# A change to a kernel

A Trainium2 kernel in Tile. Each change is traced through the code before it is run; then its result is given, and at the end why.

## The inputs

From the reference program:

~~~python
D_MODEL = 1024
BATCH = 1
SEQ = 1024
DEPTH = 1
N_META = 16
BLOCK = 128
PAD_FRONT = BLOCK - N_META
NORM_EPS = 1e-6
NEG = -1e30
SSD_HEADDIM = 64
SSD_HEADS = 16
SSD_INNER = SSD_HEADS * SSD_HEADDIM
SSD_GROUPS = 2
SSD_STATE = 128
SSD_CONV = 4
SSD_CONV_DIM = SSD_INNER + 2 * SSD_GROUPS * SSD_STATE
ATT_HEADS = 8
ATT_HEAD_DIM = 64
ATT_QK = ATT_HEADS * 2 * ATT_HEAD_DIM
ATT_V = ATT_HEADS * 2 * ATT_HEAD_DIM
D_FF = ((8 * D_MODEL // 3 + 255) // 256) * 256
SPLIT_SIZES = [SSD_INNER,
               SSD_CONV_DIM,
               SSD_HEADS,
               ATT_QK, ATT_QK, ATT_V,
               2 * D_MODEL]
IN_COLS = sum(SPLIT_SIZES)
SPLIT_POINTS = list(np.cumsum(SPLIT_SIZES)[:-1])
kernel_name = "hybrid_ssd_diffattn_gated_block"
_drawn_inputs = setup_inputs
def setup_inputs(seed: int = 0) -> dict:
    key = jax.random.key(seed)
    ks = jax.random.split(key, 24)
    f32 = jnp.float32
    nrm = lambda k, shp, s: jax.random.normal(k, shp, f32) * s
    dt0 = jnp.exp(jax.random.uniform(ks[9], (DEPTH, SSD_HEADS), f32)
                  * (math.log(0.1) - math.log(0.001)) + math.log(0.001))
    return {
        "x": nrm(ks[0], (BATCH, SEQ, D_MODEL), 1.0),
        "meta_tokens": nrm(ks[1], (N_META, D_MODEL), 1.0),
        "norm_mix_g": 1.0 + nrm(ks[2], (DEPTH, D_MODEL), 0.02),
        "w_in": nrm(ks[3], (DEPTH, D_MODEL, IN_COLS), D_MODEL ** -0.5),
        "gate_bias": nrm(ks[4], (DEPTH, 2 * D_MODEL), 0.01),
        "conv_w": nrm(ks[5], (DEPTH, SSD_CONV_DIM, SSD_CONV), SSD_CONV ** -0.5),
        "conv_b": nrm(ks[6], (DEPTH, SSD_CONV_DIM), 0.01),
        "dt_bias": dt0 + jnp.log(-jnp.expm1(-dt0)),
        "a_log": jnp.log(jax.random.uniform(ks[7], (DEPTH, SSD_HEADS), f32, 1.0, 16.0)),
        "d_skip": 1.0 + nrm(ks[8], (DEPTH, SSD_HEADS), 0.1),
        "ssd_norm_g": 1.0 + nrm(ks[10], (DEPTH, SSD_INNER), 0.02),
        "lambda_q1": nrm(ks[11], (DEPTH, ATT_HEAD_DIM), 0.1),
        "lambda_k1": nrm(ks[12], (DEPTH, ATT_HEAD_DIM), 0.1),
        "lambda_q2": nrm(ks[13], (DEPTH, ATT_HEAD_DIM), 0.1),
        "lambda_k2": nrm(ks[14], (DEPTH, ATT_HEAD_DIM), 0.1),
        "subln_g": 1.0 + nrm(ks[15], (DEPTH, 2 * ATT_HEAD_DIM), 0.02),
        "w_ssd_branch": nrm(ks[16], (DEPTH, SSD_INNER, D_MODEL), SSD_INNER ** -0.5),
        "w_attn_branch": nrm(ks[17], (DEPTH, ATT_V, D_MODEL), ATT_V ** -0.5),
        "w_out": nrm(ks[18], (DEPTH, D_MODEL, D_MODEL), D_MODEL ** -0.5),
        "norm_ffn_g": 1.0 + nrm(ks[19], (DEPTH, D_MODEL), 0.02),
        "w_gate_ffn": nrm(ks[20], (DEPTH, D_MODEL, D_FF), D_MODEL ** -0.5),
        "w_up_ffn": nrm(ks[21], (DEPTH, D_MODEL, D_FF), D_MODEL ** -0.5),
        "w_down_ffn": nrm(ks[22], (DEPTH, D_FF, D_MODEL), D_FF ** -0.5),
        "norm_final_g": 1.0 + nrm(ks[23], (D_MODEL,), 0.02),
    }
def setup_inputs(seed=0):
    import zlib
    import numpy as np
    out = dict(_drawn_inputs(seed))
    spreads = {}
    factors = {'norm_mix_g': 2.734,
     'gate_bias': 8.0,
     'conv_b': 7.863,
     'ssd_norm_g': 59.685,
     'lambda_k2': 3.793,
     'subln_g': 71.462,
     'norm_ffn_g': 13.052,
     'norm_final_g': 24.397,
     'd_skip': 40.682}
    for name, (base, spread) in spreads.items():
        noise = np.random.default_rng([zlib.crc32(name.encode()), seed]).standard_normal(out[name].shape)
        drawn = base * np.exp(spread * noise) if base else spread * noise
        out[name] = __import__('jax').numpy.asarray(drawn.astype(out[name].dtype))
    for name, factor in factors.items():
        out[name] = (out[name] * factor).astype(out[name].dtype)
    return out
~~~

## The kernel

This version passes the check below. Parts that the changes do not touch are left out, as marked.

~~~python
import math
from contextlib import ExitStack
import concourse.bass as bass
import concourse.tile as tile
from concourse import mybir
from concourse.masks import make_identity
from concourse._compat import with_exitstack
F32 = mybir.dt.float32
F32R = mybir.dt.float32r
AF = mybir.ActivationFunctionType
ALU = mybir.AluOpType
AX = mybir.AxisListType
PSUM = bass.MemoryType.PSUM
DRAM = bass.MemoryType.DRAM
P = 128
D = 1024
SEQ = 1024
NM = 16
L = SEQ + NM
NK = D // P
NT = SEQ // P
NC = NT + 1
H = 16
HD = 64
AH = 8
FF = 2816
NF = FF // P
EPS = 1e-6
LAM_INIT = 0.8 - 0.6 * math.exp(-0.3 * 0)
C_Z, C_XBC, C_DT = 0, 1024, 2560
C_Q, C_K, C_V, C_G = 2576, 3600, 4624, 5648
NG1 = 11
SCB = 3
FILL_AT = (2, 4, 6)
ALL_CH = ((0, 346), (346, 346), (692, 348))
TOK_CH = ((NM, 512), (NM + 512, 512))
# ... lines 37 to 44 left out
):
# ... lines 46 to 48 left out
    cp = ctx.enter_context(tc.tile_pool(name="cp", bufs=1))
    st = ctx.enter_context(tc.tile_pool(name="st", bufs=1))
    pp = ctx.enter_context(tc.tile_pool(name="pp", bufs=1, space=PSUM))
    dp = ctx.enter_context(tc.tile_pool(name="dp", bufs=1, space=DRAM))
    seq = [0]
    def nm(s):
        seq[0] += 1
        return f"{s}_{seq[0]}"
    def psum(tag, bufs):
        return pp.tile([P, 512], F32, tag=tag, name=nm(tag), bufs=bufs)
    def ps_mm():
        return psum("mm", 2)
    def ps_sc():
        return psum("sc", SCB)
    def ps_tp():
        return psum("tp", 2)
    def ps_av():
        return psum("av", 4 - SCB)
    def dram(shape, name):
        return dp.tile(shape, F32, name=name, tag=name)
    def split_w(src, pool, nraw, nhi, nlo, shape):
        raw = (pool if nraw else st).tile(shape, F32, tag="raw", name=nm("raw"), bufs=nraw or 2)
        nc.sync.dma_start(raw, src)
        hi = pool.tile(shape, F32R, tag="whi", name=nm("whi"), bufs=nhi)
        nc.scalar.copy(hi, raw)
        lo = pool.tile(shape, F32R, tag="wlo", name=nm("wlo"), bufs=nlo)
        nc.gpsimd.tensor_tensor(out=lo, in0=raw, in1=hi.bitcast(F32), op=ALU.subtract)
        return hi, lo
    def load_w(w, c0):
        src = w[:, c0 : c0 + P].rearrange("(k p) c -> p k c", p=P)
        return split_w(src, st, 2, 2, 2, [P, NK, P])
    def load_kh(src, pool, eng=None):
        raw = st.tile([P, 4, 256], F32, tag="raw", name=nm("raw"), bufs=2)
        nc.sync.dma_start(raw, src.rearrange("(k p) c -> p k c", p=P))
        hi = pool.tile([P, 4, 256], F32R, tag="whi", name=nm("whi"), bufs=2)
        nc.scalar.copy(hi, raw)
        lo = pool.tile([P, 4, 256], F32R, tag="wlo", name=nm("wlo"), bufs=2)
        (eng or nc.gpsimd).tensor_tensor(
            out=lo, in0=raw, in1=hi.bitcast(F32), op=ALU.subtract
        )
        return hi, lo
    def mm3(ps, lh, ll, rh, rl, first, last):
        nc.tensor.matmul(ps, lh, rh, start=first, stop=False)
        nc.tensor.matmul(ps, ll, rh, start=False, stop=False)
        nc.tensor.matmul(ps, lh, rl, start=False, stop=last)
    ident = cp.tile([P, P], F32, name="ident")
    make_identity(nc, ident)
    ones2 = cp.tile([P, 2], F32, name="ones2")
    nc.vector.memset(ones2, 1.0)
    mhalf = cp.tile([P, 8], F32, name="mhalf")
    nc.vector.memset(mhalf, -0.5)
    def rsqrt_col(dst, src, mul, eps):
        n = dst.shape[1]
        nc.vector.tensor_scalar(
            out=dst, in0=src, scalar1=mul, scalar2=eps, op0=ALU.mult, op1=ALU.add
        )
        nc.gpsimd.tensor_tensor(out=dst, in0=dst, in1=mhalf[: dst.shape[0], :n], op=ALU.pow)
    z_d = dram([SEQ, D], "z_d")
    acs_d = dram([NT, H, P], "acs_d")
    y_d = dram([SEQ, D], "y_d")
    ya_d = dram([D, SEQ], "ya_d")
    gt_d = dram([2 * D, SEQ], "gt_d")
    ga_d = dram([D, SEQ], "ga_d")
    h_d = dram([SEQ, D], "h_d")
    rs_d = dram([AH, NT, P], "rs_d")
    u_pool = tc.tile_pool(name="u_pool", bufs=1, side="right")
    up = u_pool.__enter__()
    uTh = up.tile([P, NK, L], F32R, name="uTh")
    uTl = up.tile([P, NK, L], F32R, name="uTl")
    PR_FFN, PR_SSD, PR_GB, PR_CB, PR_SUB, NPR = 0, 8, 16, 32, 44, 45
    par = cp.tile([P, NPR], F32, name="par")
    w_in2 = w_in[0]
    def load_z(n, kh, pool, eng=None):
        src = w_in2[kh * 512 : (kh + 1) * 512, C_Z + n * 256 : C_Z + (n + 1) * 256]
        return load_kh(src, pool, eng)
    def z_quarter(n, ws):
        for tp in range(NT // 2):
            ps = ps_mm()
            for j in range(2):
                o = NM + (2 * tp + j) * P
                for k in range(NK):
                    wh, wl = ws[k // 4]
                    mm3(
                        ps[:, j * 256 : (j + 1) * 256], uTh[:, k, o : o + P],
                        uTl[:, k, o : o + P], wh[:, k % 4, :], wl[:, k % 4, :],
                        k == 0, k == NK - 1,
                    )
            t = st.tile([P, 512], F32, tag="gt", name=nm("zt"), bufs=2)
            nc.scalar.activation(t, ps, AF.Tanh, scale=0.5)
            nc.vector.scalar_tensor_tensor(
                out=t, in0=t, scalar=1.0, in1=ps, op0=ALU.add, op1=ALU.mult
            )
            nc.sync.dma_start(
# ... lines 142 to 146 left out
    with tc.tile_pool(name="prep", bufs=1) as pr:
        gmx = pr.tile([P, D], F32, name="gmx")
        prow = pr.tile([NPR, P], F32, name="prow")
        xm = pr.tile([NM, D], F32, name="xm")
        xts = []
        def load_x(tb):
            xt = pr.tile([P, D], F32, tag="xt", name=nm("xt"), bufs=8)
            nc.sync.dma_start(xt, x2[tb * P : (tb + 1) * P, :])
            xts.append(xt)
# ... lines 156 to 162 left out
        for src, r0, n in (
            (norm_ffn_g, PR_FFN, 8), (ssd_norm_g, PR_SSD, 8),
            (gate_bias, PR_GB, 16), (conv_b, PR_CB, 12), (subln_g, PR_SUB, 1),
        ):
            nc.sync.dma_start(prow[r0 : r0 + n, :], src[0].rearrange("(r c) -> r c", c=P))
        def u_rows(xt, rows, o):
            xn = pr.tile([P, D], F32, tag="xn", name=nm("xn"), bufs=2)
            ss = pr.tile([P, 2], F32, tag="ss", name=nm("ss"), bufs=4)
# ... lines 171 to 200 left out
        z_quarter(0, zw0)
    def proj_T(c0, chunks, evac, psf=ps_mm):
        wh, wl = load_w(w_in2, c0)
        for o, w in chunks:
            ps = psf()
            for k in range(NK):
                mm3(
                    ps[:, :w], wh[:, k, :], wl[:, k, :], uTh[:, k, o : o + w],
                    uTl[:, k, o : o + w], k == 0, k == NK - 1,
                )
            evac(ps, o, w)
    def gates_block(b):
        def evac(ps, o, w):
            gt = st.tile([P, 512], F32, tag="gt", name=nm("gt"), bufs=2)
            nc.scalar.activation(gt, ps, AF.Tanh, scale=0.5, bias=gbh[:, b : b + 1])
            nc.sync.dma_start(gt_d[b * P : (b + 1) * P, o - NM : o - NM + w], gt)
        proj_T(C_G + b * P, TOK_CH, evac)
    gbh = cp.tile([P, 16], F32, name="gbh")
# ... lines 219 to 221 left out
    g08 = cp.tile([P, 1], F32, name="g08")
# ... lines 223 to 226 left out
    with tc.tile_pool(name="ssd", bufs=1, reuse_waits="tile") as sp:
        def t4(name):
            return sp.tile([P, L + 3], F32, tag="t4", name=nm(name), bufs=5)
        def t2(name, tag="t2", bufs=4):
            return sp.tile([P, 512], F32, tag=tag, name=nm(name), bufs=bufs)
        tri = sp.tile([P, P], F32, name="tri")
# ... lines 233 to 243 left out
        cwh = sp.tile([P, 12, 4], F32, name="cwh")
        nc.sync.dma_start(cwh, conv_w[0].rearrange("(b p) k -> p b k", p=P))
        nc.vector.tensor_scalar(out=cwh, in0=cwh, scalar1=0.5, scalar2=None, op0=ALU.mult)
        cbh = sp.tile([P, 12], F32, name="cbh")
# ... lines 248 to 250 left out
        dtb = sp.tile([P, H], F32, name="dtb")
        nc.sync.dma_start(dtb, dt_bias[0].partition_broadcast(P))
        aex = sp.tile([P, H], F32, name="aex")
        nc.sync.dma_start(aex, a_log[0].partition_broadcast(P))
        nc.scalar.activation(aex, aex, AF.Exp)
        dsk = sp.tile([P, H], F32, name="dsk")
        nc.sync.dma_start(dsk, d_skip[0].partition_broadcast(P))
        wdr = sp.tile([P, NK, H], F32, name="wdr")
        nc.sync.dma_start(wdr, w_in2[:, C_DT : C_DT + H].rearrange("(k p) c -> p k c", p=P))
        zer = sp.tile([P, NK, H], F32, name="zer")
        nc.vector.memset(zer, 0.0)
        wd = sp.tile([P, NK, 4 * H], F32R, name="wd")
# ... lines 263 to 268 left out
        fold = sp.tile([4 * H, H], F32, name="fold")
# ... lines 270 to 272 left out
        def time_steps():
# ... lines 274 to 289 left out
            def small(name):
                return sp.tile([P, NC, H], F32, tag=name, name=name)
# ... lines 292 to 351 left out
        xs = sp.tile([P, NC, D], F32, name="xs")
        bT = sp.tile([P, 2, L], F32, name="bT")
        cT = sp.tile([P, 2, L], F32, name="cT")
        bk = sp.tile([P, NC, 256], F32, name="bk")
# ... lines 356 to 402 left out
        for c in range(NC):
            R = NM if c == 0 else P
# ... lines 405 to 411 left out
            for g in range(2):
# ... lines 413 to 426 left out
                snew = sp.tile([P, 512], F32, tag="state", name=nm("state"), bufs=4)
# ... lines 428 to 444 left out
            cbm = sp.tile([P, 2, P], F32, tag="cbm", name=nm("cbm"), bufs=2)
# ... lines 446 to 495 left out
    with tc.tile_pool(name="att", bufs=1, reuse_waits="tile") as ap:
        base = ap.tile([P, L], F32, name="base")
# ... lines 498 to 505 left out
        lq = ap.tile([P, 4, HD], F32, name="lq")
# ... lines 507 to 509 left out
        lam = ap.tile([P, 4], F32, name="lam")
# ... lines 511 to 519 left out
        vms = [ap.tile([P, P], F32R, name=f"vm{i}") for i in range(2)]
        ams = [ap.tile([P, 256], F32R, name=f"am{i}") for i in range(2)]
# ... lines 522 to 525 left out
        kls = [[ap.tile([P, L], F32R, name=f"kl{i}{c}") for c in range(2)] for i in range(2)]
# ... lines 527 to 537 left out
        for h in range(AH):
            slope = 2.0 ** (-(h + 1))
            qsc = HD ** -0.5 / slope
            q0 = ap.tile([P, SEQ], F32R, tag="q0", name=nm("q0"), bufs=2)
            q1 = ap.tile([P, SEQ], F32R, tag="q1", name=nm("q1"), bufs=2)
            k0 = ap.tile([P, L], F32R, tag="k0", name=nm("k0"), bufs=2)
            k1 = ap.tile([P, L], F32R, tag="k1", name=nm("k1"), bufs=2)
            kl = kls[h % 2]
            vT = ap.tile([P, L], F32, tag="vT", name=nm("vT"), bufs=1)
            vh = ap.tile([P, NT, P], F32R, tag="vh", name=nm("vh"), bufs=2)
            vl = ap.tile([P, NT, P], F32R, tag="vl", name=nm("vl"), bufs=2)
            def evac_q(ps, o, w):
                o -= NM
                for t, s, r in ((q0, 0, 64), (q1, 64, 0)):
                    hi = t[s : s + 64, o : o + w]
                    nc.scalar.activation(hi, ps[s : s + 64, :w], AF.Copy, scale=qsc)
                    nc.vector.scalar_tensor_tensor(
                        out=t[r : r + 64, o : o + w], in0=ps[s : s + 64, :w], scalar=qsc,
                        in1=hi.bitcast(F32), op0=ALU.mult, op1=ALU.subtract,
                    )
            def evac_k(ps, o, w):
                for t, s, low in ((k0, 0, kl[0]), (k1, 64, kl[1])):
                    hi = t[s : s + 64, o : o + w]
                    nc.scalar.copy(hi, ps[s : s + 64, :w])
                    nc.vector.tensor_tensor(
                        out=low[s : s + 64, o : o + w], in0=ps[s : s + 64, :w],
                        in1=hi.bitcast(F32), op=ALU.subtract,
                    )
# ... lines 566 to 595 left out
            c0 = ap.tile([P, NT], F32, tag="c0", name=nm("c0"), bufs=2)
            ms = ap.tile([P, NT], F32, tag="ms", name=nm("ms"), bufs=2)
            for pr2 in range(NT // 2):
                arows = []
                for i in (2 * pr2, 2 * pr2 + 1):
                    W = NM + (i + 1) * P
# ... lines 602 to 606 left out
                    mx = ap.tile([P, 8], F32, tag="mx", name=nm("mx"), bufs=4)
                    sm = ap.tile([P, 4], F32, tag="sm", name=nm("sm"), bufs=4)
                    sts = []
                    for comp, (qt, kt) in enumerate(((q0, k0), (q1, k1))):
                        S = ap.tile([P, L], F32, tag="S", name=nm("S"), bufs=6)
# ... lines 612 to 652 left out
                for gi, grp in enumerate(groups):
# ... lines 654 to 676 left out
                    ath = ap.tile([P, 512], F32R, tag="ath", name=nm("ath"), bufs=2)
                    atl = ap.tile([P, 512], F32R, tag="atl", name=nm("atl"), bufs=2)
# ... lines 679 to 689 left out
                oT = ap.tile([P, 256], F32, tag="oT", name=nm("oT"), bufs=2)
                nc.scalar.copy(oT, po[:, :256])
                nc.sync.dma_start(ya_d[h * P : (h + 1) * P, qs2], oT)
                sq = ap.tile([P, 256], F32, tag="sq", name=nm("sq"), bufs=1)
# ... lines 694 to 706 left out
            rsT = ap.tile([NT, P], F32, tag="rsT", name=nm("rsT"), bufs=1)
            nc.vector.tensor_copy(rsT, prs[:NT, :P])
            nc.sync.dma_start(rs_d[h], rsT)
    pool_a = tc.tile_pool(name="pool_a", bufs=1, reuse_waits="tile")
    ap2 = pool_a.__enter__()
    wk_pool = tc.tile_pool(name="wk", bufs=1, reuse_waits="tile")
    wk = wk_pool.__enter__()
    brp = tc.tile_pool(name="brp", bufs=1, reuse_waits="tile")
    mp = brp.__enter__()
    def t1k(name, tag):
        return mp.tile([P, SEQ], F32, tag=tag, name=nm(name), bufs=2)
    def load_ya(pool):
        th = pool.tile([P, NK, SEQ], F32R, tag="h", name=nm("sh"))
        tl = pool.tile([P, NK, SEQ], F32R, tag="l", name=nm("sl"))
        for k in range(NK):
            raw = t1k("braw", "y")
            nc.sync.dma_start(raw, ya_d[k * P : (k + 1) * P, :])
            rb = t1k("rb", "zz")
            nc.sync.dma_start(rb, rs_d[k].rearrange("b q -> (b q)").partition_broadcast(P))
            nc.vector.scalar_tensor_tensor(
                out=raw, in0=raw, scalar=g08, in1=rb, op0=ALU.mult, op1=ALU.mult
            )
            nc.scalar.copy(th[:, k, :], raw)
            nc.vector.tensor_tensor(
                out=tl[:, k, :], in0=raw, in1=th[:, k, :].bitcast(F32), op=ALU.subtract
            )
        return th, tl
    for f in fill:
        f()
    YA = load_ya(ap2)
    u_pool.__exit__(None, None, None)
    pool_b = tc.tile_pool(name="pool_b", bufs=1, side="right", reuse_waits="tile")
    bp = pool_b.__enter__()
    yzh = bp.tile([P, NK, SEQ], F32R, tag="h", name="yzh")
    yzl = bp.tile([P, NK, SEQ], F32R, tag="l", name="yzl")
    def norm_yz(tb):
        ts = slice(tb * P, (tb + 1) * P)
        y = t1k("y", "y")
        nc.sync.dma_start(y, y_d[ts, :])
        zz = t1k("zz", "zz")
        nc.sync.dma_start(zz, z_d[ts, :])
        ss = mp.tile([P, 2], F32, tag="ss", name=nm("ss"), bufs=2)
        nc.vector.tensor_tensor(out=y, in0=y, in1=zz, op=ALU.mult)
        nc.scalar.activation(zz, y, AF.Square, accum_out=ss[:, 0:1])
        rsqrt_col(ss[:, 1:2], ss[:, 0:1], 1.0 / D, 4.0 * EPS)
        nc.vector.tensor_scalar(
            out=y, in0=y, scalar1=ss[:, 1:2], scalar2=None, op0=ALU.mult
        )
        for q in range(2):
            pt = ps_tp()
            for j in range(4):
                b = 4 * q + j
                nc.tensor.transpose(pt[:, j * P : (j + 1) * P], y[:, b * P : (b + 1) * P], ident)
            gq = par[:, PR_SSD + 4 * q : PR_SSD + 4 * q + 4]
            z3 = zz[:, q * 512 : (q + 1) * 512].rearrange("p (j t) -> p j t", t=P)
            nc.vector.tensor_tensor(
                out=z3, in0=pt.rearrange("p (j t) -> p j t", t=P),
                in1=gq.unsqueeze(2).to_broadcast([P, 4, P]), op=ALU.mult,
            )
            hi = yzh[:, 4 * q : 4 * q + 4, ts]
            nc.scalar.copy(hi, z3)
            nc.vector.tensor_tensor(
                out=yzl[:, 4 * q : 4 * q + 4, ts], in0=z3, in1=hi.bitcast(F32), op=ALU.subtract
            )
    def branch(w, dbk, th, tl, evac):
        wh, wl = load_w(w, dbk * P)
        for t in range(2):
            ts = slice(t * 512, t * 512 + 512)
            ps = ps_mm()
            for k in range(NK):
                mm3(
                    ps, wh[:, k, :], wl[:, k, :], th[:, k, ts], tl[:, k, ts], k == 0,
                    k == NK - 1,
                )
            evac(ps, ts)
    yah, yal = YA
    for b in range(8):
        tg = t1k("tg", "tg")
        nc.sync.dma_start(tg, gt_d[D + b * P : D + (b + 1) * P, :])
        def evac(ps, ts):
            nc.vector.scalar_tensor_tensor(
                out=tg[:, ts], in0=tg[:, ts], scalar=1.0, in1=ps, op0=ALU.add, op1=ALU.mult
            )
        branch(w_attn_branch[0], b, yah, yal, evac)
        nc.sync.dma_start(ga_d[b * P : (b + 1) * P, :], tg)
        if b < 4:
            norm_yz(2 * b)
            norm_yz(2 * b + 1)
    mh = ap2.tile([P, NK, SEQ], F32R, tag="h", name="mh")
    ml = ap2.tile([P, NK, SEQ], F32R, tag="l", name="ml")
    for b in range(8):
# ... lines 798 to 800 left out
        nc.sync.dma_start(ga, ga_d[b * P : (b + 1) * P, :])
        def evac(ps, ts):
            nc.vector.scalar_tensor_tensor(
                out=tg[:, ts], in0=tg[:, ts], scalar=1.0, in1=ps, op0=ALU.add, op1=ALU.mult
            )
            nc.vector.tensor_tensor(out=tg[:, ts], in0=tg[:, ts], in1=ga[:, ts], op=ALU.add)
            nc.scalar.copy(mh[:, b, ts], tg[:, ts])
            nc.vector.tensor_tensor(
                out=ml[:, b, ts], in0=tg[:, ts], in1=mh[:, b, ts].bitcast(F32), op=ALU.subtract
            )
        branch(w_ssd_branch[0], b, yzh, yzl, evac)
    brp.__exit__(None, None, None)
    u2h, u2l = [], []
    with tc.tile_pool(name="wop", bufs=1, reuse_waits="tile") as wp:
        for t in range(2):
            hts = []
            for j in range(4):
                tok = (4 * t + j) * P
                ht = wp.tile([P, D], F32, tag="ht", name=nm("ht"), bufs=6)
                nc.sync.dma_start(ht, x2[tok : tok + P, :])
                hts.append(ht)
            for n in range(4):
                ws = []
                for kh in range(2):
                    src = w_out[0][kh * 512 : (kh + 1) * 512, n * 256 : (n + 1) * 256]
                    ws.append(load_kh(src, (st, wk)[kh]))
                for jp in range(2):
                    ps = (ps_mm, ps_sc)[jp]()
                    for j in range(2):
                        o = (4 * t + 2 * jp + j) * P
                        for k in range(NK):
                            wh, wl = ws[k // 4]
                            mm3(
                                ps[:, j * 256 : (j + 1) * 256], mh[:, k, o : o + P],
                                ml[:, k, o : o + P], wh[:, k % 4, :], wl[:, k % 4, :], k == 0,
                                k == NK - 1,
                            )
                    for j in range(2):
                        hc = hts[2 * jp + j][:, n * 256 : (n + 1) * 256]
                        nc.vector.scalar_tensor_tensor(
                            out=hc, in0=ps[:, j * 256 : (j + 1) * 256], scalar=0.5, in1=hc,
                            op0=ALU.mult, op1=ALU.add,
                        )
            u2 = bp.tile([P, 2, NK, 512], F32R, tag="h" if t == 0 else "l", name=nm("u2"))
            uh, ul = u2[:, 0], u2[:, 1]
            u2h.append(uh)
            u2l.append(ul)
            for j in range(4):
                tok = (4 * t + j) * P
                ht = hts[j]
                nc.sync.dma_start(h_d[tok : tok + P, :], ht)
                xn = wp.tile([P, D], F32, tag="xn", name=nm("xn"), bufs=1)
                ss = wp.tile([P, 2], F32, tag="ss", name=nm("ss"), bufs=4)
                nc.scalar.activation(xn, ht, AF.Square, accum_out=ss[:, 0:1])
                rsqrt_col(ss[:, 1:2], ss[:, 0:1], 1.0 / D, EPS)
                nc.vector.tensor_scalar(
                    out=ht, in0=ht, scalar1=ss[:, 1:2], scalar2=None, op0=ALU.mult
                )
            for k in range(NK):
                pt = ps_tp()
                for j in range(4):
                    nc.tensor.transpose(
                        pt[:, j * P : (j + 1) * P], hts[j][:, k * P : (k + 1) * P], ident
                    )
                g = par[:, PR_FFN + k : PR_FFN + k + 1]
                nc.scalar.activation(uh[:, k, :], pt, AF.Copy, scale=g)
                nc.vector.scalar_tensor_tensor(
                    out=ul[:, k, :], in0=pt, scalar=g, in1=uh[:, k, :].bitcast(F32),
                    op0=ALU.mult, op1=ALU.subtract,
                )
    wk_pool.__exit__(None, None, None)
    pool_a.__exit__(None, None, None)
    with tc.tile_pool(name="ffn", bufs=1, reuse_waits="tile") as fp:
        hid = []
        for f in range(NF):
            gh, gl = ahead if f == 1 else load_w(w_gate_ffn[0], f * P)
            uh, ul = load_w(w_up_ffn[0], f * P)
            if f == 0:
                src = w_gate_ffn[0][:, P : 2 * P].rearrange("(k p) c -> p k c", p=P)
                ahead = split_w(src, fp, 0, 1, 1, [P, NK, P])
            hd = fp.tile([P, SEQ], F32, tag=f"hid{f}", name=nm("hid"))
            hid.append(hd)
            for t in range(2):
                pg = ps_mm()
                for k in range(NK):
                    mm3(pg, gh[:, k, :], gl[:, k, :], u2h[t][:, k, :], u2l[t][:, k, :], k == 0,
                        k == NK - 1)
                pu = ps_sc()
                for k in range(NK):
                    mm3(pu, uh[:, k, :], ul[:, k, :], u2h[t][:, k, :], u2l[t][:, k, :], k == 0,
                        k == NK - 1)
                hs = hd[:, t * 512 : (t + 1) * 512]
                nc.scalar.activation(hs, pg, AF.Silu)
                nc.vector.tensor_tensor(out=hs, in0=hs, in1=pu, op=ALU.mult)
        pool_b.__exit__(None, None, None)
        with tc.tile_pool(name="dn", bufs=1, side="right", reuse_waits="tile") as dn:
            gf = fp.tile([P, D], F32, name="gf")
            nc.sync.dma_start(gf, norm_final_g.partition_broadcast(P))
            for t in range(2):
                accs = [ps_mm(), ps_mm(), ps_sc(), ps_sc(), ps_sc(), ps_tp(), ps_tp(), ps_av()]
                for f0 in range(0, NF, 2):
                    ops = []
                    for f in (f0, f0 + 1):
                        src = w_down_ffn[0][f * P : (f + 1) * P, :].rearrange(
                            "p (a c) -> p a c", c=P
                        )
                        if t == 1 and f0 == NF - 2:
                            wh, wl = split_w(src, dn, 0, 2, 2, [P, NK, P])
                        else:
                            wh, wl = split_w(src, st, 2, 2, 2, [P, NK, P])
                        wh = wh.rearrange("p a c -> p (a c)")
                        wl = wl.rearrange("p a c -> p (a c)")
                        ah = fp.tile([P, 512], F32R, tag="ah", name=nm("ah"), bufs=3)
                        al = fp.tile([P, 512], F32R, tag="al", name=nm("al"), bufs=3)
                        hs = hid[f][:, t * 512 : (t + 1) * 512]
                        nc.scalar.copy(ah, hs)
                        nc.vector.tensor_tensor(
                            out=al, in0=hs, in1=ah.bitcast(F32), op=ALU.subtract
                        )
                        ops.append((f, wh, wl, ah, al))
                    order = [(o, j) for o in ops for j in range(4)]
                    if f0 == NF - 2:
                        order = [(o, j) for j in range(4) for o in ops]
                    for (f, wh, wl, ah, al), j in order:
                        for n in range(2):
                            mm3(
                                accs[2 * j + n], ah[:, j * P : (j + 1) * P],
                                al[:, j * P : (j + 1) * P], wh[:, n * 512 : (n + 1) * 512],
                                wl[:, n * 512 : (n + 1) * 512], f == 0, f == NF - 1,
                            )
                hrs = []
                for j in range(4):
                    tok = (4 * t + j) * P
                    ht = dn.tile([P, D], F32, tag="hr", name=nm("hr"), bufs=5)
                    nc.sync.dma_start(ht, h_d[tok : tok + P, :])
                    hrs.append(ht)
                def fin_add(j):
                    ht = hrs[j]
                    for n in range(2):
                        hc = ht[:, n * 512 : (n + 1) * 512]
                        nc.vector.tensor_tensor(out=hc, in0=hc, in1=accs[2 * j + n], op=ALU.add)
                    jk = dn.tile([P, D], F32, tag="jk", name=nm("jk"), bufs=4)
                    ss = dn.tile([P, 4], F32, tag="ss", name=nm("ss"), bufs=4)
                    for n in range(2):
                        cs = slice(n * 512, (n + 1) * 512)
                        nc.scalar.activation(
                            jk[:, cs], ht[:, cs], AF.Square, scale=D ** -0.5,
                            accum_out=ss[:, n : n + 1],
                        )
                    nc.vector.scalar_tensor_tensor(
# ... lines 951 to 953 left out
                    nc.gpsimd.tensor_tensor(
                        out=ss[:, 3:4], in0=ss[:, 2:3], in1=mhalf[:, 0:1], op=ALU.pow
                    )
                    for n in range(2 * t):
                        cs = slice(n * 512, (n + 1) * 512)
                        (nc.vector, nc.gpsimd)[n if j < 3 else 0].tensor_tensor(
                            out=ht[:, cs], in0=ht[:, cs], in1=gf[:, cs], op=ALU.mult
                        )
                    return ht, jk, ss
                def fin_out(j, ht, jk, ss):
                    tok = (4 * t + j) * P
                    for n in range(2):
                        cs = slice(n * 512, (n + 1) * 512)
                        if t == 0:
                            nc.vector.scalar_tensor_tensor(
                                out=jk[:, cs], in0=ht[:, cs], scalar=ss[:, 3:4], in1=gf[:, cs],
                                op0=ALU.mult, op1=ALU.mult,
                            )
                        elif n == 0:
                            nc.vector.tensor_scalar(
                                out=jk[:, cs], in0=ht[:, cs], scalar1=ss[:, 3:4], scalar2=None,
                                op0=ALU.mult,
                            )
                        else:
                            nc.scalar.activation(
                                jk[:, cs], ht[:, cs], AF.Copy, scale=ss[:, 3:4]
                            )
                        nc.sync.dma_start(out2[tok : tok + P, cs], jk[:, cs])
                held = fin_add(0)
                for j in range(1, 4):
                    nxt = fin_add(j)
                    fin_out(j - 1, *held)
                    held = nxt
                fin_out(3, *held)
TC_KW = {"schedule_with_timeline_sim": True}
_INS = [
    "x", "meta_tokens", "norm_mix_g", "w_in", "gate_bias", "conv_w", "conv_b", "dt_bias",
    "a_log", "d_skip", "ssd_norm_g", "lambda_q1", "lambda_k1", "lambda_q2", "lambda_k2",
    "subln_g", "w_ssd_branch", "w_attn_branch", "w_out", "norm_ffn_g", "w_gate_ffn",
    "w_up_ffn", "w_down_ffn", "norm_final_g",
]
_OUTS = [((1, 1024, 1024), "float32")]
def kernel(**inputs):
    import numpy as _np
    import concourse.bacc as _bacc
    import concourse.tile as _tile
    from concourse import mybir as _mybir
    from concourse.bass_utils import run_bass_kernel_spmd as _run
    nc = _bacc.Bacc("TRN2", target_bir_lowering=False, num_devices=1)
    arrays, args = {}, []
    for name in _INS:
        a = _np.ascontiguousarray(inputs[name])
        arrays[f"in_{name}_dram"] = a
        args.append(
            nc.dram_tensor(
# ... lines 1009 to 1011 left out
    for i, (shape, dtype) in enumerate(_OUTS):
        dt = _mybir.dt.from_np(_np.dtype(dtype))
        args.append(nc.dram_tensor(f"out_{i}_dram", shape, dt, kind="ExternalOutput").ap())
    with _tile.TileContext(nc, **TC_KW) as tc:
        tile_hybrid_block(tc, *args)
    r = _run(nc, [arrays], core_ids=[0])
    return r.results[0]["out_0_dram"]
~~~

## The check

Each version is built for the chip and then run in the instruction-level simulator with its race detector on. The run must end, and the outputs must be finite and agree with the reference within bounds. A version can fail by a data race, a semaphore race, a deadlock, NaN or inf, wrong values, a read of memory that it has not written, or a refusal by the build. The simulator fills memory that was never written with NaN and refuses most reads of bytes that still belong to an earlier tile. Tile gives a tile its slot at its first write; tiles of one tag take their slots in the order in which the code first writes them, while other ready work may be reordered; a deadlock over slots is found when the kernel is built.

## Change 1, to the kernel above

~~~diff
--- before.py
+++ after.py
@@ -110,6 +110,7 @@
     gt_d = dram([2 * D, SEQ], "gt_d")
     ga_d = dram([D, SEQ], "ga_d")
     h_d = dram([SEQ, D], "h_d")
+    hid_d = dram([FF, SEQ], "hid_d")
     rs_d = dram([AH, NT, P], "rs_d")
     u_pool = tc.tile_pool(name="u_pool", bufs=1, side="right")
     up = u_pool.__enter__()
@@ -738,7 +739,7 @@
     pool_b = tc.tile_pool(name="pool_b", bufs=1, side="right", reuse_waits="tile")
     bp = pool_b.__enter__()
     yzh = bp.tile([P, NK, SEQ], F32R, tag="h", name="yzh")
-    yzl = bp.tile([P, NK, SEQ], F32R, tag="l", name="yzl")
+    yzl = [bp.tile([P, 4, SEQ], F32R, tag="l", name=f"yzl{q}", bufs=2) for q in range(2)]
     def norm_yz(tb):
         ts = slice(tb * P, (tb + 1) * P)
         y = t1k("y", "y")
@@ -766,7 +767,7 @@
             hi = yzh[:, 4 * q : 4 * q + 4, ts]
             nc.scalar.copy(hi, z3)
             nc.vector.tensor_tensor(
-                out=yzl[:, 4 * q : 4 * q + 4, ts], in0=z3, in1=hi.bitcast(F32), op=ALU.subtract
+                out=yzl[q][:, :, ts], in0=z3, in1=hi.bitcast(F32), op=ALU.subtract
             )
     def branch(w, dbk, th, tl, evac):
         wh, wl = load_w(w, dbk * P)
@@ -775,11 +776,11 @@
             ps = ps_mm()
             for k in range(NK):
                 mm3(
-                    ps, wh[:, k, :], wl[:, k, :], th[:, k, ts], tl[:, k, ts], k == 0,
+                    ps, wh[:, k, :], wl[:, k, :], th[:, k, ts], tl[k // 4][:, k % 4, ts], k == 0,
                     k == NK - 1,
                 )
             evac(ps, ts)
-    yah, yal = YA
+    yah, yal = YA[0], (YA[1][:, 0:4], YA[1][:, 4:8])
     for b in range(8):
         tg = t1k("tg", "tg")
         nc.sync.dma_start(tg, gt_d[D + b * P : D + (b + 1) * P, :])
@@ -810,13 +811,25 @@
             )
         branch(w_ssd_branch[0], b, yzh, yzl, evac)
     brp.__exit__(None, None, None)
-    u2h, u2l = [], []
+    ffn_pool = tc.tile_pool(name="ffn", bufs=1, reuse_waits="tile")
+    fp = ffn_pool.__enter__()
+    KH = NK // 2
+    def parts(src, i):
+        return src[:, 2 * i], src[:, 2 * i + 1]
+    t1b = bp.tile([P, 4, KH, 512], F32R, tag="h", name="t1b")
+    B11, B4 = parts(t1b, 0), parts(t1b, 1)
+    u2f = bp.tile([P, NK, 512], F32, tag="l", name="u2f", bufs=2)
+    comb = {}
+    def split_to(dst, src, eng):
+        hi, lo = dst
+        nc.scalar.copy(hi, src)
+        eng.tensor_tensor(out=lo, in0=src, in1=hi.bitcast(F32), op=ALU.subtract)
     with tc.tile_pool(name="wop", bufs=1, reuse_waits="tile") as wp:
         for t in range(2):
             hts = []
             for j in range(4):
                 tok = (4 * t + j) * P
-                ht = wp.tile([P, D], F32, tag="ht", name=nm("ht"), bufs=6)
+                ht = wp.tile([P, D], F32, tag="ht", name=nm("ht"), bufs=5)
                 nc.sync.dma_start(ht, x2[tok : tok + P, :])
                 hts.append(ht)
             for n in range(4):
@@ -841,60 +854,187 @@
                             out=hc, in0=ps[:, j * 256 : (j + 1) * 256], scalar=0.5, in1=hc,
                             op0=ALU.mult, op1=ALU.add,
                         )
-            u2 = bp.tile([P, 2, NK, 512], F32R, tag="h" if t == 0 else "l", name=nm("u2"))
-            uh, ul = u2[:, 0], u2[:, 1]
-            u2h.append(uh)
-            u2l.append(ul)
             for j in range(4):
                 tok = (4 * t + j) * P
                 ht = hts[j]
                 nc.sync.dma_start(h_d[tok : tok + P, :], ht)
-                xn = wp.tile([P, D], F32, tag="xn", name=nm("xn"), bufs=1)
-                ss = wp.tile([P, 2], F32, tag="ss", name=nm("ss"), bufs=4)
-                nc.scalar.activation(xn, ht, AF.Square, accum_out=ss[:, 0:1])
-                rsqrt_col(ss[:, 1:2], ss[:, 0:1], 1.0 / D, EPS)
+                jk = st.tile([P, 512], F32, tag="gt", name=nm("jk"), bufs=2)
+                ss = wp.tile([P, 4], F32, tag="ss", name=nm("ss"), bufs=4)
+                for n in range(2):
+                    nc.scalar.activation(
+                        jk, ht[:, n * 512 : (n + 1) * 512], AF.Square, accum_out=ss[:, n : n + 1]
+                    )
+                nc.vector.tensor_tensor(
+                    out=ss[:, 2:3], in0=ss[:, 0:1], in1=ss[:, 1:2], op=ALU.add
+                )
+                rsqrt_col(ss[:, 3:4], ss[:, 2:3], 1.0 / D, EPS)
                 nc.vector.tensor_scalar(
-                    out=ht, in0=ht, scalar1=ss[:, 1:2], scalar2=None, op0=ALU.mult
-                )
-            for k in range(NK):
+                    out=ht, in0=ht, scalar1=ss[:, 3:4], scalar2=None, op0=ALU.mult
+                )
+            def u2T(k):
                 pt = ps_tp()
                 for j in range(4):
                     nc.tensor.transpose(
                         pt[:, j * P : (j + 1) * P], hts[j][:, k * P : (k + 1) * P], ident
                     )
-                g = par[:, PR_FFN + k : PR_FFN + k + 1]
-                nc.scalar.activation(uh[:, k, :], pt, AF.Copy, scale=g)
+                return pt, par[:, PR_FFN + k : PR_FFN + k + 1]
+            def direct(dst, ki, pt, g):
+                hi, lo = dst[0][:, ki, :], dst[1][:, ki, :]
+                nc.scalar.activation(hi, pt, AF.Copy, scale=g)
                 nc.vector.scalar_tensor_tensor(
-                    out=ul[:, k, :], in0=pt, scalar=g, in1=uh[:, k, :].bitcast(F32),
+                    out=lo, in0=pt, scalar=g, in1=hi.bitcast(F32), op0=ALU.mult,
+                    op1=ALU.subtract,
+                )
+            def combine(dst, ki, emit):
+                tmp = st.tile([P, 512], F32, tag="gt", name=nm("cs"), bufs=2)
+                emit(tmp)
+                split_to((dst[0][:, ki, :], dst[1][:, ki, :]), tmp, nc.gpsimd)
+            if t == 0:
+                for k in range(NK):
+                    pt, g = u2T(k)
+                    nc.scalar.activation(u2f[:, k, :], pt, AF.Copy, scale=g)
+                    if k < KH:
+                        direct(B11, k, pt, g)
+                for ki in range(KH):
+                    combine(
+                        B4, ki,
+                        lambda tmp: nc.vector.tensor_tensor(
+                            out=tmp, in0=u2f[:, KH + ki, :], in1=u2f[:, ki, :], op=ALU.subtract
+                        ),
+                    )
+                continue
+            t2a = ap2.tile([P, 4, KH, 512], F32R, tag="h", name="t2a")
+            B22, B3 = parts(t2a, 0), parts(t2a, 1)
+            cs = []
+            for ki in range(KH):
+                c = wk.tile([P, 2, 512], F32, tag=("whi", "wlo")[ki % 2], name=nm("c"), bufs=2)
+                cs.append(c)
+                for half in range(2):
+                    pt, g = u2T(half * KH + ki)
+                    nc.scalar.activation(c[:, half, :], pt, AF.Copy, scale=g)
+                    if half:
+                        direct(B22, ki, pt, g)
+            for ki in range(KH):
+                combine(
+                    B3, ki,
+                    lambda tmp: nc.vector.tensor_tensor(
+                        out=tmp, in0=cs[ki][:, 0, :], in1=cs[ki][:, 1, :], op=ALU.subtract
+                    ),
+                )
+            t2b = ap2.tile([P, 4, KH, 512], F32R, tag="l", name="t2b")
+            B1, B6 = parts(t2b, 0), parts(t2b, 1)
+            for dst, half in ((B1, 1), (B6, 0)):
+                for ki in range(KH):
+                    combine(
+                        dst, ki,
+                        lambda tmp: nc.vector.tensor_tensor(
+                            out=tmp, in0=u2f[:, ki, :], in1=cs[ki][:, half, :], op=ALU.add
+                        ),
+                    )
+    with tc.tile_pool(name="ffw", bufs=1, reuse_waits="tile") as fw:
+        b7 = fw.tile([P, 2, KH, 512], F32R, name="b7")
+        B7 = parts(b7, 0)
+        for ki in range(KH):
+            combine(
+                B7, ki,
+                lambda tmp: nc.vector.scalar_tensor_tensor(
+                    out=tmp, in0=cs[ki][:, 1, :], scalar=-1.0, in1=u2f[:, KH + ki, :],
                     op0=ALU.mult, op1=ALU.subtract,
-                )
-    wk_pool.__exit__(None, None, None)
-    pool_a.__exit__(None, None, None)
-    with tc.tile_pool(name="ffn", bufs=1, reuse_waits="tile") as fp:
-        hid = []
-        for f in range(NF):
-            gh, gl = ahead if f == 1 else load_w(w_gate_ffn[0], f * P)
-            uh, ul = load_w(w_up_ffn[0], f * P)
-            if f == 0:
-                src = w_gate_ffn[0][:, P : 2 * P].rearrange("(k p) c -> p k c", p=P)
-                ahead = split_w(src, fp, 0, 1, 1, [P, NK, P])
-            hd = fp.tile([P, SEQ], F32, tag=f"hid{f}", name=nm("hid"))
-            hid.append(hd)
-            for t in range(2):
-                pg = ps_mm()
-                for k in range(NK):
-                    mm3(pg, gh[:, k, :], gl[:, k, :], u2h[t][:, k, :], u2l[t][:, k, :], k == 0,
-                        k == NK - 1)
-                pu = ps_sc()
-                for k in range(NK):
-                    mm3(pu, uh[:, k, :], ul[:, k, :], u2h[t][:, k, :], u2l[t][:, k, :], k == 0,
-                        k == NK - 1)
-                hs = hd[:, t * 512 : (t + 1) * 512]
-                nc.scalar.activation(hs, pg, AF.Silu)
-                nc.vector.tensor_tensor(out=hs, in0=hs, in1=pu, op=ALU.mult)
+                ),
+            )
+        BV = {1: B1, 2: B11, 3: B3, 4: B4, 5: B22, 6: B6, 7: B7}
+        def weights7(w, pair, pool):
+            r = []
+            for kh in range(2):
+                t = pool.tile([P, 4, 256], F32, tag="raw", name=nm("raw"), bufs=2)
+                nc.sync.dma_start(
+                    t,
+                    w[kh * 512 : (kh + 1) * 512, pair * 256 : (pair + 1) * 256].rearrange(
+                        "(k p) c -> p k c", p=P
+                    ),
+                )
+                r.append(t)
+            A11, A21 = r[0][:, :, 0:P], r[0][:, :, P : 2 * P]
+            A12, A22 = r[1][:, :, 0:P], r[1][:, :, P : 2 * P]
+            def two(pool, tags):
+                ts = [pool.tile([P, 2, KH, P], F32R, tag=t, name=nm(t), bufs=2) for t in tags]
+                return [(ts[0][:, i], ts[1][:, i]) for i in range(2)]
+            def one():
+                return tuple(
+                    fp.tile([P, KH, P], F32R, tag=t, name=nm(t), bufs=2) for t in ("hi1", "lo1")
+                )
+            s21 = two(st, ("whi", "wlo"))
+            s67 = two(wk, ("whi", "wlo"))
+            out = {}
+            def combo(i, dst, a, b, op):
+                tmp = st.tile([P, KH, P], F32, tag="gt", name=nm("sm"), bufs=2)
+                nc.vector.tensor_tensor(out=tmp, in0=a, in1=b, op=op)
+                split_to(dst, tmp, nc.gpsimd)
+                out[i] = dst
+            def plain(i, a):
+                out[i] = one()
+                split_to(out[i], a, nc.gpsimd)
+            combo(2, s21[0], A21, A22, ALU.add)
+            plain(4, A22)
+            combo(5, one(), A11, A12, ALU.add)
+            plain(3, A11)
+            combo(1, s21[1], A11, A22, ALU.add)
+            combo(6, s67[0], A21, A11, ALU.subtract)
+            combo(7, s67[1], A22, A12, ALU.subtract)
+            return out
+        def product(ps, A, i, first):
+            ah, al = A[i]
+            for ki in range(KH):
+                bh, bl = BV[i][0][:, ki, :], BV[i][1][:, ki, :]
+                for n, (a, b) in enumerate(((ah, bh), (al, bh), (ah, bl))):
+                    nc.tensor.matmul(
+                        ps, a[:, ki, :], b, start=first and ki == 0 and n == 0,
+                        stop=ki == KH - 1 and n == 2, skip_group_check=True,
+                    )
+        T1, T2 = slice(0, 512), slice(512, SEQ)
+        vtt = nc.vector.tensor_tensor
+        def half_ffn(A, T, X, Y, Z, V, first_pair):
+            s = T[:, 1, T2]
+            product(X, A, 2, True)
+            nc.scalar.copy(T[:, 1, T1], X)
+            if first_pair:
+                yield
+            product(Y, A, 5, True)
+            vtt(out=s, in0=Y, in1=T[:, 1, T1], op=ALU.add)
+            product(X, A, 4, False)
+            vtt(out=T[:, 0, T1], in0=X, in1=s, op=ALU.subtract)
+            product(Y, A, 3, False)
+            vtt(out=s, in0=Y, in1=s, op=ALU.subtract)
+            product(Z, A, 1, True)
+            vtt(out=s, in0=Z, in1=s, op=ALU.add)
+            product(V, A, 6, True)
+            vtt(out=s, in0=V, in1=s, op=ALU.add)
+            product(Z, A, 7, False)
+            vtt(out=T[:, 0, T1], in0=Z, in1=T[:, 0, T1], op=ALU.add)
+        for pair in range(NF // 2):
+            gu = bp.tile([P, 2, 2, SEQ], F32, tag="l", name=nm("gu"), bufs=2)
+            G, U = gu[:, 0], gu[:, 1]
+            banks = (ps_mm(), ps_mm(), ps_sc(), ps_sc()), (ps_sc(), ps_tp(), ps_tp(), ps_av())
+            A = weights7(w_gate_ffn[0], pair, st)
+            X, Y, Z, V = banks[0]
+            list(half_ffn(A, G, X, Y, Z, V, False))
+            nc.scalar.activation(G[:, 1, T1], X, AF.Silu)
+            nc.scalar.activation(G[:, 0, T2], Y, AF.Silu)
+            nc.scalar.activation(G[:, 1, T2], G[:, 1, T2], AF.Silu)
+            nc.scalar.activation(G[:, 0, T1], G[:, 0, T1], AF.Silu)
+            A = weights7(w_up_ffn[0], pair, fw)
+            X, Y, Z, V = banks[1]
+            list(half_ffn(A, U, X, Y, Z, V, False))
+            vtt(out=G[:, 1, T1], in0=G[:, 1, T1], in1=X, op=ALU.mult)
+            vtt(out=G[:, 0, T2], in0=G[:, 0, T2], in1=Y, op=ALU.mult)
+            vtt(out=G[:, 1, T2], in0=G[:, 1, T2], in1=U[:, 1, T2], op=ALU.mult)
+            vtt(out=G[:, 0, T1], in0=G[:, 0, T1], in1=U[:, 0, T1], op=ALU.mult)
+            nc.sync.dma_start(
+                hid_d[2 * pair * P : (2 * pair + 2) * P, :].rearrange("(f p) t -> p f t", p=P), G
+            )
         pool_b.__exit__(None, None, None)
         with tc.tile_pool(name="dn", bufs=1, side="right", reuse_waits="tile") as dn:
-            gf = fp.tile([P, D], F32, name="gf")
+            gf = dn.tile([P, D], F32, name="gf")
             nc.sync.dma_start(gf, norm_final_g.partition_broadcast(P))
             for t in range(2):
                 accs = [ps_mm(), ps_mm(), ps_sc(), ps_sc(), ps_sc(), ps_tp(), ps_tp(), ps_av()]
@@ -910,9 +1050,12 @@
                             wh, wl = split_w(src, st, 2, 2, 2, [P, NK, P])
                         wh = wh.rearrange("p a c -> p (a c)")
                         wl = wl.rearrange("p a c -> p (a c)")
-                        ah = fp.tile([P, 512], F32R, tag="ah", name=nm("ah"), bufs=3)
-                        al = fp.tile([P, 512], F32R, tag="al", name=nm("al"), bufs=3)
-                        hs = hid[f][:, t * 512 : (t + 1) * 512]
+                        ah = fp.tile([P, 512], F32R, tag="hi1", name=nm("ah"), bufs=2)
+                        al = fp.tile([P, 512], F32R, tag="lo1", name=nm("al"), bufs=2)
+                        hs = st.tile([P, 512], F32, tag="gt", name=nm("hs"), bufs=2)
+                        nc.sync.dma_start(
+                            hs, hid_d[f * P : (f + 1) * P, t * 512 : (t + 1) * 512]
+                        )
                         nc.scalar.copy(ah, hs)
                         nc.vector.tensor_tensor(
                             out=al, in0=hs, in1=ah.bitcast(F32), op=ALU.subtract
@@ -985,6 +1128,9 @@
                     fin_out(j - 1, *held)
                     held = nxt
                 fin_out(3, *held)
+    ffn_pool.__exit__(None, None, None)
+    wk_pool.__exit__(None, None, None)
+    pool_a.__exit__(None, None, None)
 TC_KW = {"schedule_with_timeline_sim": True}
 _INS = [
     "x", "meta_tokens", "norm_mix_g", "w_in", "gate_bias", "conv_w", "conv_b", "dt_bias",
~~~

### Trace

1. The diff, hunk by hunk.
 - DRAM tile `hid_d` [2816, 1024].
 - `yzl`: two [P,4,SEQ] tiles, tag "l", bufs=2, `norm_yz` and `branch` index them; `yal` becomes two views.
 - `ffn` pool opens before `wop`; `t1b` (tag "h"), `u2f` (tag "l"); "ht" bufs 6 to 5.
 - Norm: `jk` in st "gt", `ss` four wide, two half sums.
 - `B1`..`B7` built in `t1b`, `t2a`, `t2b`, `b7`; `c` tiles in wk "whi"/"wlo".
 - FFN becomes seven products each for gate and up per pair, over eight PSUM banks; result goes to `hid_d`.
 - Down projection loads `hs` from `hid_d`; `ah`/`al` use "hi1"/"lo1", bufs=2; `gf` moves to `dn`; pool exits move to the end.

2. `yzl`. For q=0,1 the write `yzl[q][:, :, ts]` is [P,4,128], like `hi`. The read `tl[k // 4][:, k % 4, ts]` gives k=0 tile 0 row 0, k=5 tile 1 row 1, k=7 tile 1 row 3. `YA[1][:, 4:8]` gives the same rows for attention. The indices agree.

3. Slots of bp. Tag "l" holds 4·1024·4 = 16384 bytes per tile: `yzl0`, `yzl1`, `u2f` (8·512·4), `gu` (2·2·1024·4). `u2f` takes a slot after the last `w_ssd_branch` matmul; the first `gu` takes the other, the second `gu` needs `u2f` dead. The last reader of `u2f` is the `B7` combine, which comes before any `gu`. Tag "h": `yzh` then `t1b`, both 32768 bytes. Nothing is held past its successor.

4. ap2 and wk. `t2a` (tag "h") follows `mh`, `t2b` (tag "l") follows `ml`; their first writes come after the t=1 output matmuls, the last readers of `mh`/`ml`. The four `c` tiles (2·512·4 = 4096 bytes) take whi, wlo, whi, wlo: two per tag, bufs=2, all live to `B7`. `s67` writes those tags only after. Do `c` tiles wait on themselves? No, the earlier occupants are `w_out` halves, freed by matmuls that precede the transposes.

5. Space, left: pool_a 65536, wk 16384, st 8192·3+4096 = 28672, ffn hi1/lo1 4·2048 = 8192; right: bp 65536. Sum 184320. With `wop`: 5·4096 plus small, 204800. The old version was 176128 + 6·4096 + 4096 = 204800, apart from its `ss`. With `ffw`: `b7` 16384 + raw 8192 gives 208896. Printed cp tiles (`ident` 512, `par` 180, and small ones) add under 900, so about 209.8 thousand against about 212,800 (about 208 KiB, as the Trainium skill's SBUF page gives). Three kilobytes remain, if the left-out lines add no large cp or st tile; none is printed. `dn`: 20480+16384+4096+16384 = 57344, below the 65536 that bp gave up.

6. Algebra. A block (f, k): `A21` is kh 0, second 128 columns; `A12` is kh 1, first columns. B blocks: `u2f[ki]`=B11, `u2f[KH+ki]`=B21, `c[:,0]`=B12, `c[:,1]`=B22. `B4`=B21−B11, `B3`=B12−B22, `B1`=B11+B22, `B6`=B11+B12, `B7`=−B22−B21 against A22−A12, so product 7 is (A12−A22)(B21+B22). These are Strassen's seven.
 Through `half_ffn`: X=M2, copied to T[1,T1]; s=M5+M2; X=M2+M4=C21; T[0,T1]=X−s=M4−M5; Y=M5+M3=C12; s=Y−s=M3−M2; then +M1, +M6 = C22; Z=M1+M7; T[0,T1]=M1+M7+M4−M5=C11. The SiLU and multiply lines use X for [1,T1], Y for [0,T2], s for [1,T2], T for [0,T1]. All four match. Lambdas that capture `ki` are called at once in `combine`.

7. PSUM accumulation. `product(X, A, 4, False)` has start False on every matmul after X was read by `nc.scalar.copy`. Does it add or overwrite? The skill's PSUM page says the bits stay set until the next clearing matmul in that bank and quadrant; each of X, Y, Z, V has its own 2 KiB bank (`[P, 512]` F32), so no other start touches it. It adds. Bank count: mm 2, sc 2, then sc 1, tp 2, av 1, eight in all. X is read by vector (`in0=X`) and later by ACT's Silu; Tile orders any two engines on one bank of a tensor. Each `vtt` has one PSUM input. In `split_to`, GpSimd only sees `tmp`, raw slices, and `hi`/`lo`, all SBUF.

8. hi1/lo1 with bufs=2, three `one()` tiles per `weights7`: first writes in the order 4, 5, 3. Pair 0 gate: tile 4 in slot 0, tile 5 in slot 1, tile 3 waits until product 4 frees slot 0. Product 4 must follow `nc.scalar.copy(T[:, 1, T1], X)`, which is written later on ACT than tile 3's `scalar.copy`. Is this a cycle? In strict code order on ACT it would be. But first writes of one tag keep order, while other ready work may be reordered; the X copy writes `T`, tag "l", whose slot is free, and needs only product 2. It is ready work and can be placed before tile 3's copy. Then product 5 (tile 5 has a slot), product 4, slot 0 freed, tile 3, product 3. The PE order 2, 5, 4, 3 needs nothing from tile 3 before product 4. So the graph has no cycle.

9. The same test for the up half: 4' takes slot 1 after product 5; 5' takes slot 0 after product 3; 3' takes slot 1 after product 4'. Tag "gt" (bufs=2) runs 2,5,1,6,7,2',5'...: sm5' waits for product 3, which needs no later gt tile; products 1, 6, 7 use gt tiles earlier in order. st whi: gate `s21`, up `s21`, then pair 1's after product 1 of pair 0. wk likewise after product 7. `raw` of pair 1 waits for `plain(3, A11)`, which is earlier work. Pair 5 and pair 10 repeat this. All waits point backwards in data flow.

10. `hid_d`: pair p writes rows 256p to 256p+255 with (f p) split, so f=2p+i lands on rows f·128, matching columns pair·256+i·128. Pair 10 ends at 2816. Read `hid_d[f * P : ...]` for t=0,1 covers just what was written; a DRAM pool tile is tracked as `gt_d` is. `ah`, 512·4 = 2048 bytes, equals hi1's [4,128] size. The last block (f0=20) interleaves two f's: two tiles live, bufs=2, enough.

11. Norm hunk: `ss[:, n:n+1]` both written before the add; `rsqrt_col` gets [P,1] columns. "ht" with 5: the t=1 loads beyond the first wait for t=0's transposes and `h_d` stores, which do not depend on t=1. Pools close in stack order on each side: `dn` in `ffw` in `ffn` in wk in pool_a, and bp before `dn`. fin_add is partly left out; its printed lines are untouched.

12. Weighing. No wrong index, unwritten read, or overfull space was found. The riskiest new access is tile 3's first write into a two-slot tag while ACT still owes X's copy; it closes because `nc.scalar.copy(T[:, 1, T1], X)` depends only on product 2 and may be placed first. Smaller risks are the thin space margin and `skip_group_check`. The forecast is a pass, with a slot deadlock as the main alternative.

Verdict before the run: it passes the check (chance of passing: 79 in 100).

### Result

The version passed the check. It also gave the right result on a Trainium2 chip.

## Why change 1 passed

A near version deadlocked:

~~~text
DeadlockException: Deadlock detected!
Tile raw_1953_12619 (needed by I-12620, InstDMACopy from kernel.py::955) is waiting for a slot of tag 'raw' of pool 'st' (bufs=2); all of that tag's slots are held by raw_1936_12486, raw_1937_12488.
Tile c_1898_12359 (needed by I-12365, InstActivation from kernel.py::914) is waiting for a slot of tag 'ht' of pool 'wop' (bufs=5); all of that tag's slots are held by c_1895_12344, ht_1851_11843, ht_1852_11845, ht_1853_11847, ht_1854_11849.
Tile tp_1902_12375 (needed by I-12376, InstMatmult from kernel.py::877) is waiting for a slot of tag 'tp' of pool 'pp' (bufs=2); all of that tag's slots are held by tp_1899_12360, tp_1900_12366.
[cut]
~~~

From that version to this one (the hunks that bear on the fault; 7 others are left out):

~~~diff
--- before.py
+++ after.py
@@ -905,8 +905,8 @@
                 continue
             t2a = ap2.tile([P, 4, KH, 512], F32R, tag="h", name="t2a")
-            B22, B3 = parts("B22", t2a, 0), parts("B3", t2a, 1)
+            B22, B3 = parts(t2a, 0), parts(t2a, 1)
             cs = []
             for ki in range(KH):
-                c = wp.tile([P, 2, 512], F32, tag="ht", name=nm("c"), bufs=5)
+                c = wk.tile([P, 2, 512], F32, tag=("whi", "wlo")[ki % 2], name=nm("c"), bufs=2)
                 cs.append(c)
                 for half in range(2):
@@ -932,25 +932,20 @@
                         ),
                     )
-            b7 = [
-                [wk.tile([P, 2, 512], F32R, tag=tag, name=nm("b7"), bufs=2) for _ in range(2)]
-                for tag in ("whi", "wlo")
-            ]
-            for ki in range(KH):
-                tmp = st.tile([P, 512], F32, tag="gt", name=nm("cs"), bufs=2)
-                nc.vector.scalar_tensor_tensor(
+    with tc.tile_pool(name="ffw", bufs=1, reuse_waits="tile") as fw:
+        b7 = fw.tile([P, 2, KH, 512], F32R, name="b7")
+        B7 = parts(b7, 0)
+        for ki in range(KH):
+            combine(
+                B7, ki,
+                lambda tmp: nc.vector.scalar_tensor_tensor(
                     out=tmp, in0=cs[ki][:, 1, :], scalar=-1.0, in1=u2f[:, KH + ki, :],
                     op0=ALU.mult, op1=ALU.subtract,
-                )
-                split_to(
-                    (b7[0][ki // 2][:, ki % 2, :], b7[1][ki // 2][:, ki % 2, :]), tmp, nc.gpsimd
-                )
-    kvw = lambda b: [(b[0][:, ki, :], b[1][:, ki, :]) for ki in range(KH)]
-    BV = {1: kvw(B1), 2: kvw(B11), 3: kvw(B3), 4: kvw(B4), 5: kvw(B22), 6: kvw(B6)}
-    BV[7] = [(b7[0][ki // 2][:, ki % 2, :], b7[1][ki // 2][:, ki % 2, :]) for ki in range(KH)]
-    with tc.tile_pool(name="ffw", bufs=1, reuse_waits="tile") as fw:
-        def weights7(w, pair):
+                ),
+            )
+        BV = {1: B1, 2: B11, 3: B3, 4: B4, 5: B22, 6: B6, 7: B7}
+        def weights7(w, pair, pool):
             r = []
             for kh in range(2):
-                t = st.tile([P, 4, 256], F32, tag="raw", name=nm("raw"), bufs=2)
+                t = pool.tile([P, 4, 256], F32, tag="raw", name=nm("raw"), bufs=2)
                 nc.sync.dma_start(
                     t,
~~~

The weakest place is the four `c` tiles. Each stays live until the B7 combine reads `cs[ki][:, 1, :]`, so all four need slots together. This version writes `c = wk.tile(... tag=("whi", "wlo")[ki % 2], ... bufs=2)`: two tags of two slots, whose earlier holders are `w_out` halves, freed by matmuls that come before the transposes.

The near version wrote `c = wp.tile(... tag="ht", ... bufs=5)`. There the message shows `c_1898` waiting while `c_1895` and four `ht` tiles hold all five slots. Every `ht` is read by every `u2T(k)` transpose, so none is released until the last one. The later transposes need a `tp` slot, and `tp_1899` and `tp_1900` are held: by the name counter they are the two transposes of the pass that made `c_1898`, and both are evacuated into it. That closes the cycle. The `raw_1953` entry is likely downstream: `weights7` reads only weights, but its temporaries probably queue in tag `gt` behind those of the stuck combines.

The near version's b7 tiles took all four of those `wk` slots, while `cs` is still read to build them. Here `b7` is in `fw`.

The rule, that a tile waits until its tag has a released slot, comes from the code's `bufs` and the message.

The trace in hindsight. The forecast was right. Step 4 decided it: four `c` tiles, two per tag, live to `B7`, prior holders freed first.

Step 7 is false in "Each `vtt` has one PSUM input": the two `vtt` lines multiplying by `U[:, 1, T2]` and `U[:, 0, T1]` have none.

Step 8 is false in "tile 3 waits until product 4 frees slot 0": `product(Y, A, 5, True)` is written before product 4, so tile 5's slot is released first, with no need for X's copy. Step 9's slots and waits are wrong with it: 4' waits for product 4, 5' for product 3, and 3' for product 5', not 4'. Step 12 repeats the slip, since tile 3's first write does not wait for X's copy.

The byte sums 184320, 204800 and 208896 recount correctly. Step 5's margin and step 11's `fin_add` rested on left-out lines; the passing build settles space and slots.

To carry over. When tiles are moved into a tag shared with tiles they are computed from, count how many of both must be live at once against `bufs`, and check that no source needs a later destination to be written before it can be released.
